# A change to a kernel

A Trainium2 kernel in Tile. Each change is traced through the code before it is run; then its result is given, and at the end why.

## The inputs

From the reference program:

~~~python
D_MODEL = 1024
BATCH = 1
SEQ = 512
DEPTH = 1
DEC_BATCH = 8
DEC_SEQ = 1
PAST_LEN = 1024
PAGE_SIZE = 128
ATT_GROUPS = ((128, 1), (512, 4), (2048, 16))
N_GROUPS = 3
ATT_HEADS = 8
ATT_HEAD_DIM = 64
ATT_WIDTH = N_GROUPS * ATT_HEADS * ATT_HEAD_DIM
ATT_OUT = ATT_HEADS * ATT_HEAD_DIM
HG_HEADS = 8
HG_DK = 128
HG_DV = D_MODEL // HG_HEADS
HG_CHUNK = 64
PEER_HEADS = 8
PEER_KEYS = 128
PEER_EXPERTS = PEER_KEYS * PEER_KEYS
PEER_TOPK = 16
PEER_QDIM = 256
PEER_HALF = PEER_QDIM // 2
PEER_BLOCK = 256
EPS = 1e-6
IN_SPLITS = (ATT_WIDTH, ATT_WIDTH, ATT_WIDTH, HG_HEADS * HG_DK, HG_HEADS * HG_DK, HG_HEADS * HG_DV, HG_HEADS * HG_DV, D_MODEL, D_MODEL)
IN_WIDTH = sum(IN_SPLITS)
IN_OFFSETS = tuple(int(o) for o in np.cumsum(IN_SPLITS)[:-1])
kernel_name = 'hybrid_dilswa_hgrn2_peer_step'
_drawn_inputs = setup_inputs
def setup_inputs(seed: int = 0) -> dict:
    key = jax.random.key(seed)
    ks = iter(jax.random.split(key, 32))
    def nrm(shape, scale=1.0):
        return jax.random.normal(next(ks), shape, jnp.float32) * scale
    def gain(shape):
        return 1.0 + 0.02 * jax.random.normal(next(ks), shape, jnp.float32)
    kv_tail = (2, ATT_HEADS, ATT_HEAD_DIM)
    return {
        'x_prompt': nrm((BATCH, SEQ, D_MODEL)),
        'x_sample': nrm((DEC_BATCH, DEC_SEQ, D_MODEL)),
        'cache_kv_w128': nrm((DEPTH, DEC_BATCH, min(ATT_GROUPS[0][0], PAST_LEN)) + kv_tail),
        'cache_kv_w512': nrm((DEPTH, DEC_BATCH, min(ATT_GROUPS[1][0], PAST_LEN)) + kv_tail),
        'cache_kv_w2048': nrm((DEPTH, DEC_BATCH, min(ATT_GROUPS[2][0], PAST_LEN)) + kv_tail),
        'state_hgrn': nrm((DEPTH, DEC_BATCH, HG_HEADS, HG_DK, HG_DV), 0.5),
        'c_prompt': nrm((BATCH, D_MODEL)),
        'c_sample': nrm((DEC_BATCH, D_MODEL)),
        'w_ada': nrm((DEPTH, D_MODEL, 6 * D_MODEL), 0.5 * D_MODEL ** -0.5),
        'b_ada': nrm((DEPTH, 6 * D_MODEL), 0.02),
        'norm1_w': gain((DEPTH, D_MODEL)),
        'norm2_w': gain((DEPTH, D_MODEL)),
        'w_in': nrm((DEPTH, D_MODEL, IN_WIDTH), D_MODEL ** -0.5),
        'q_norm_w': gain((DEPTH, ATT_HEAD_DIM)),
        'k_norm_w': gain((DEPTH, ATT_HEAD_DIM)),
        'hg_lb_logits': nrm((DEPTH + 1, HG_HEADS * HG_DK)),
        'hg_norm_w': gain((DEPTH, HG_DV)),
        'w_br_a': nrm((DEPTH, ATT_OUT, D_MODEL), ATT_OUT ** -0.5),
        'w_br_b': nrm((DEPTH, HG_HEADS * HG_DV, D_MODEL), (HG_HEADS * HG_DV) ** -0.5),
        'w_o': nrm((DEPTH, D_MODEL, D_MODEL), D_MODEL ** -0.5),
        'w_peer_q': nrm((DEPTH, D_MODEL, PEER_HEADS * PEER_QDIM), D_MODEL ** -0.5),
        'peer_subkeys': nrm((DEPTH, 2, PEER_KEYS, PEER_HALF), PEER_HALF ** -0.5),
        'peer_u': nrm((DEPTH, PEER_EXPERTS, D_MODEL), D_MODEL ** -0.5),
        'peer_v': nrm((DEPTH, PEER_EXPERTS, D_MODEL), PEER_HEADS ** -0.5),
    }
def setup_inputs(seed=0):
    import zlib
    import numpy as np
    out = dict(_drawn_inputs(seed))
    spreads = {}
    factors = {'cache_kv_w128': 5.661,
     'cache_kv_w512': 5.106,
     'cache_kv_w2048': 7.142,
     'norm1_w': 2.874,
     'norm2_w': 18.774,
     'q_norm_w': 8.0,
     'k_norm_w': 4.185,
     'hg_norm_w': 8.0}
    for name, (base, spread) in spreads.items():
        noise = np.random.default_rng([zlib.crc32(name.encode()), seed]).standard_normal(out[name].shape)
        drawn = base * np.exp(spread * noise) if base else spread * noise
        out[name] = __import__('jax').numpy.asarray(drawn.astype(out[name].dtype))
    for name, factor in factors.items():
        out[name] = (out[name] * factor).astype(out[name].dtype)
    return out
~~~

## The kernel

This version passes the check below. Parts that the changes do not touch are left out, as marked.

~~~python
from contextlib import ExitStack
from functools import partial
import numpy as np
import concourse.bass as bass
import concourse.tile as tile
from concourse import mybir
from concourse.masks import make_identity
from concourse._compat import with_exitstack
F32 = mybir.dt.float32
F32R = mybir.dt.float32r
BF16 = mybir.dt.bfloat16
I32 = mybir.dt.int32
U32 = mybir.dt.uint32
U8 = mybir.dt.uint8
AF = mybir.ActivationFunctionType
ALU = mybir.AluOpType
AX = mybir.AxisListType
PSUM = bass.MemoryType.PSUM
DRAM = bass.MemoryType.DRAM
P = 128
D = 1024
KC = D // P
NT = 512
NS = 8
N = NT + NS
NH = N // 2
EPS = 1e-6
NEG = -1.0e30
LEVELS = (64, 32, 16, 8, 4, 2, 1)
NGE = 20
NB = 3 * P
NCAND = 4 * 16 + 12 * 4
GI = 4
RAW = 4
LAG = 4
GT = ((), (0,), (1,), (2,), (3,), (4,), (5,), (6,7))
AT = (0, 0, 1, 1, 1, 1, 1, 1)
AH = (0, 1, 2)
def shape_constants():
    j = np.arange(P)
    t = np.arange(NT)
    m0 = np.full((P, 4, NT), NEG, np.float32)
    for r in range(4):
        d = (r + 4 * j)[:, None] - t[None, :]
        m0[:, r][(d >= 0) & (d <= 128)] = 0.0
    d = j[:, None] - j[None, :]
    m12 = np.full((P, 2, P), NEG, np.float32)
    m12[:, 0][d >= 0] = 0.0
    m12[:, 1][(d >= 0) & (d % 4 == 0)] = 0.0
    lv = np.zeros((P, len(LEVELS) + 2, 64), np.float32)
    s = j[:, None]
    for i, L in enumerate(LEVELS):
        q = j[j // L % 2 == 1][None, :]
        lv[:, i] = (s // (2 * L) == q // (2 * L)) & (s // L % 2 == 0)
    lv[:, -2:] = (s == j[None, :]).reshape(P, 2, 64)
    reset = np.ones((P, NT), np.float32)
    reset[:, ::P] = 0.0
    iota = np.broadcast_to(np.arange(P, dtype=np.float32), (P, P)).copy()
    bd = np.zeros((P, P), np.float32)
    bd[:64, :64] = bd[64:, 64:] = 1.0 / 64
    return {"m0": m0.reshape(P, -1), "m12": m12.reshape(P, -1), "lv": lv.reshape(P, -1),
            "reset": reset, "iota": iota, "bd": bd}
@with_exitstack
def layer(ctx, tc, A, O, K):
    nc = tc.nc
    act, dve, pool, pe, dma, dma2 = nc.scalar, nc.vector, nc.gpsimd, nc.tensor, nc.sync, nc.sync
    cp = ctx.enter_context(tc.tile_pool(name="cp", bufs=1))
    dr = ctx.enter_context(tc.tile_pool(name="dr", bufs=1, space=DRAM))
    ident = cp.tile([P, P], F32, name="ident")
    make_identity(nc, ident)
    eps = cp.tile([P, 1], F32, name="eps")
    pool.memset(eps, EPS)
    ones_d = cp.tile([P, P], F32, name="ones_d")
    pool.memset(ones_d, 1.0 / D)
    iota = cp.tile([P, P], F32, name="iota")
    cols = cp.tile([P, 84], F32, name="cols")
    modsT = cp.tile([P, 48, 10], F32, name="modsT")
    c20 = cp.tile([P, KC, 20], F32R, name="c20")
    a1 = cp.tile([P, KC, 9], F32, name="a1")
    a2 = cp.tile([P, KC, 9], F32, name="a2")
    lb = cp.tile([P, 8], F32, name="lb")
    oml = cp.tile([P, 8], F32, name="oml")
    wq8 = cp.tile([P, 1], F32, name="wq8")
    d_x = dr.tile([P, KC, N], F32, name="d_x")
    d_s = dr.tile([KC, 2, P, N], F32, name="d_s")
    d_q = dr.tile([NS, 3, 512], F32, name="d_q")
    d_kv = dr.tile([NS, 3, 2, 512], F32, name="d_kv")
    d_hv = dr.tile([8, NS, P], F32, name="d_hv")
    d_h2 = dr.tile([NS, D], F32, name="d_h2")
    d_si = dr.tile([NS, 8, 16], I32, name="d_si")
    d_sg = dr.tile([NS, 8, 16], F32, name="d_sg")
    d_G = dr.tile([NB // 32, P, P * 32], F32, name="d_G")
    def col(i):
        return cols[:, i:i + 1]
    C_B, C_N1, C_N2, C_L0, C_L1, C_Q, C_K, C_HG = 0, 48, 56, 64, 72, 80, 81, 82
    def split(hi, lo, src, eng=None):
        act.activation(hi, src, AF.Copy)
        return (eng or dve).tensor_tensor(out=lo, in0=src, in1=hi.bitcast(F32), op=ALU.subtract)
    pP = ctx.enter_context(tc.tile_pool(name="pP", bufs=2, space=PSUM))
    pA = ctx.enter_context(tc.tile_pool(name="pA", bufs=4, space=PSUM))
    wp = ctx.enter_context(tc.tile_pool(name="wp", bufs=3, side="right"))
    yb = ctx.enter_context(tc.tile_pool(name="yb", bufs=1, side="right"))
    mix = ExitStack()
    xp = mix.enter_context(tc.tile_pool(name="xp", bufs=1, side="right"))
    hs_ = ExitStack()
    fp = hs_.enter_context(tc.tile_pool(name="fp", bufs=1))
    def bank(name="pa"):
        return pA.tile([P, 512], F32, tag="pa", name=name)
    def pair_bank():
        return pP.tile([P, 2, 512], F32, tag="pp", name="pp")
    def half(ps):
        return ps[:, :, :NH]
    def two(t):
        return t.rearrange("p (s n) -> p s n", s=2)
    def yblk(name):
        return yb.tile([P, N], F32, tag="yb", name=name, bufs=6)
    def wtile(tag, dt, bufs=3):
        return wp.tile([P, KC * P], dt, tag=tag, name=tag, bufs=bufs)
    def wload(src, kc, width, eng=None):
        raw = wtile("raw", F32, RAW)
        r = raw[:, :kc * width].rearrange("p (k c) -> p k c", k=kc)
        dma.dma_start(r, src.rearrange("(k p) c -> p k c", p=P))
        hi, lo = wtile("whi", F32R), wtile("wlo", F32R)
        n = kc * width
        split(hi[:, :n], lo[:, :n], raw[:, :n], eng)
        return [x[:, :n].rearrange("p (k c) -> p k c", k=kc) for x in (hi, lo)]
    def proj(src, kc, xhi, xlo, eng=None):
        whi, wlo = wload(src, kc, P, eng)
        ps = pair_bank()
        for k in range(kc):
            first, last = k == 0, k == kc - 1
            for w, x, n in ((whi, xhi, 0), (whi, xlo, 1), (wlo, xhi, 2)):
                for s in range(2):
                    pe.matmul(ps[:, s, :NH], w[:, k, :], x[:, k, s * NH:(s + 1) * NH],
                              start=first and n == 0, stop=last and n == 2)
        return ps
    def mods(lo_s, hi_s):
        for s in range(lo_s, hi_s):
            pb = pair_bank()
            ps, pt = pb[:, 0], pb[:, 1]
            for k2 in range(2):
                whi, wlo = wload(A["w_ada"][0, k2 * 512:(k2 + 1) * 512, s * 256:(s + 1) * 256], 4, 256)
                for k in range(4):
                    kk = k2 * 4 + k
                    pe.matmul(ps[0:20, :256], c20[:, kk, :], whi[:, k, :], start=kk == 0, stop=False)
                    pe.matmul(ps[0:10, :256], c20[:, kk, 0:10], wlo[:, k, :], start=False, stop=kk == 7)
            mrow = yblk("mrow")[:20, :256]
            act.activation(mrow, ps[0:20, :256], AF.Copy)
            for i in range(2):
                pe.transpose(out=pt[:, i * 20:i * 20 + 20], in_=mrow[:, i * P:(i + 1) * P], identity=ident[:20, :20])
            p3 = pt[:, :40].rearrange("p (i n) -> p i n", i=2)
            m3 = modsT[:, 2 * s:2 * s + 2]
            dve.tensor_tensor(out=m3, in0=p3[:, :, 0:10], in1=cols[:, 2 * s:2 * s + 2, None].to_broadcast([P, 2, 10]), op=ALU.add)
            dve.tensor_tensor(out=m3, in0=p3[:, :, 10:20], in1=m3, op=ALU.add)
    def gain(a, sc0, w0):
        dve.scalar_tensor_tensor(out=a, in0=modsT[:, sc0:sc0 + 8, 0:9], scalar=1.0,
                                 in1=cols[:, w0:w0 + 8, None].to_broadcast([P, 8, 9]),
                                 op0=ALU.add, op1=ALU.mult)
    def rms_bc(src):
        ps = pair_bank()
        for c in range(KC):
            sq = yblk("sq")
            act.activation(sq, src[:, c], AF.Square)
            for s in range(2):
                pe.matmul(ps[:, s, :NH], ones_d, sq[:, s * NH:(s + 1) * NH], start=c == 0, stop=c == KC - 1)
        rs = yblk("rs")
        act.activation(two(rs), half(ps), AF.Sqrt, bias=eps)
        dve.reciprocal(rs, rs)
        return rs
    def modulate(src, rs, a, sh0, hi, lo, hs, each=None):
        dve.tensor_tensor(out=hs, in0=src[:, :, NT:], in1=rs[:, None, NT:].to_broadcast([P, KC, NS]), op=ALU.mult)
        dve.tensor_mul(hs, hs, a[:, :, 1:9])
        dve.tensor_add(hs, hs, modsT[:, sh0:sh0 + 8, 1:9])
        split(hi[:, :, NT:], lo[:, :, NT:], hs)
        for c in range(KC):
            t = yblk("t")
            dve.tensor_mul(t[:, :NT], src[:, c, :NT], rs[:, :NT])
            dve.tensor_scalar(t[:, :NT], t[:, :NT], a[:, c, 0:1], modsT[:, sh0 + c, 0:1], op0=ALU.mult, op1=ALU.add)
            split(hi[:, c, :NT], lo[:, c, :NT], t[:, :NT], pool if c % 2 else dve)
            if each:
                each(c, t)
    hT_hi = fp.tile([P, KC, N], F32R, name="hT_hi")
    hT_lo = fp.tile([P, KC, N], F32R, name="hT_lo")
    with tc.tile_pool(name="st", bufs=1) as st:
        xT = st.tile([P, KC, N], F32, name="xT")
        rows = st.tile([84, P], F32, name="rows")
# ... lines 187 to 195 left out
        c10 = st.tile([10, D], F32, name="c10")
# ... lines 197 to 199 left out
        x_tm = st.tile([P, 4, D], F32, name="x_tm")
        xs = st.tile([NS, D], F32, name="xs")
# ... lines 202 to 205 left out
        pc = bank()
        pe.transpose(out=pc[:, :84], in_=rows, identity=ident[:84, :84])
        dve.tensor_copy(cols, pc[:, :84])
        dve.tensor_scalar(wq8, col(C_Q), 0.125, None, op0=ALU.mult)
        sg = st.tile([10, D], F32, name="sg")
# ... lines 211 to 213 left out
        for c in range(KC):
            pe.transpose(out=pc[:, c * 10:c * 10 + 10], in_=sg[:, c * P:(c + 1) * P], identity=ident[:10, :10])
        cT = st.tile([P, KC, 10], F32, name="cT")
        dve.tensor_copy(cT, pc[:, :80].rearrange("p (c n) -> p c n", n=10))
        act.activation(c20[:, :, 0:10], cT, AF.Copy)
        dve.tensor_tensor(out=c20[:, :, 10:20], in0=cT, in1=c20[:, :, 0:10].bitcast(F32), op=ALU.subtract)
        mx = st.tile([P, 8], F32, name="mx")
        e0 = st.tile([P, 8], F32, name="e0")
        e1 = st.tile([P, 8], F32, name="e1")
# ... lines 223 to 232 left out
        gain(a1, 8, C_N1)
        for c in range(KC):
            pt = bank("px")
            for i in range(4):
                pe.transpose(out=pt[:, i * P:(i + 1) * P], in_=x_tm[:, i, c * P:(c + 1) * P], identity=ident)
            act.activation(xT[:, c, :NT], pt, AF.Copy)
        pt = bank("px")
        for c in range(KC):
            pe.transpose(out=pt[:, c * 8:c * 8 + 8], in_=xs[:, c * P:(c + 1) * P], identity=ident[:NS, :NS])
        dve.tensor_copy(xT[:, :, NT:], pt[:, :64].rearrange("p (c n) -> p c n", n=8))
        dma2.dma_start(d_x, xT)
        rs = rms_bc(xT)
        hs = st.tile([P, KC, NS], F32, name="hs")
        modulate(xT, rs, a1, 0, hT_hi, hT_lo, hs)
    att = xp.tile([P, 4, N], F32, name="att")
    hg = xp.tile([P, KC, N], F32, name="hg")
    ph_ = ExitStack()
    hb = ph_.enter_context(tc.tile_pool(name="hb", bufs=1))
    def hblk(name):
        return hb.tile([P, N], F32, tag="hb", name=name, bufs=12)
    def wcol(c0):
        return A["w_in"][0, :, c0:c0 + P]
    def norm_bc(x, lhsT, pl):
        sq = pl("sq")
        act.activation(sq, x, AF.Square)
        rs = pl("rs")
        for s in range(2):
            ps = bank("pn")
            pe.matmul(ps[:, :NH], lhsT, sq[:, s * NH:(s + 1) * NH], start=True, stop=True)
            act.activation(rs[:, s * NH:(s + 1) * NH], ps[:, :NH], AF.Sqrt, bias=eps)
        dve.reciprocal(rs, rs)
        return rs
    def r4(t):
        return t[:, :NT].rearrange("p (j r) -> p r j", r=4)
    with tc.tile_pool(name="at", bufs=2) as at:
        m0 = at.tile([P, 4, NT], BF16, name="m0", bufs=1)
        m12 = at.tile([P, 256], F32, name="m12", bufs=1)
        bd = at.tile([P, P], F32, name="bd", bufs=1)
        pool.dma_start(m0, K["m0"].rearrange("p (r s) -> p r s", r=4))
        dma2.dma_start(m12, K["m12"])
        dma2.dma_start(bd, K["bd"])
        kvp = (O["kv128_p"], O["kv512_p"], O["kv2048_p"])
        kvs = (O["kv128_s"], O["kv512_s"], O["kv2048_s"])
        for hp in range(4):
            q, k, v, vtm = {}, {}, {}, {}
            h2 = slice(2 * hp, 2 * hp + 2)
            for g in range(3):
                for t, dst, w in ((0, q, wq8), (1, k, col(C_K)), (2, v, None)):
                    ps = proj(wcol(t * 1536 + g * 512 + hp * P), KC, hT_hi, hT_lo)
                    x = at.tile([P, N], F32, tag="qkv", name="x", bufs=15)
                    act.activation(two(x), half(ps), AF.Copy)
                    if w is not None:
                        rs = norm_bc(x, bd, lambda n: at.tile([P, N], F32, tag=n, name=n, bufs=2))
                        dve.scalar_tensor_tensor(out=x, in0=x, scalar=w, in1=rs, op0=ALU.mult, op1=ALU.mult)
                    dst[g] = x
                vt = at.tile([P, 4, P], F32, tag=f"vt{g}", name="vt", bufs=1)
                pv = bank("pv")
                for r in range(4):
                    pe.transpose(out=pv[:, r * P:(r + 1) * P],
                                 in_=v[g][:, r * P:(r + 1) * P] if g == 0 else r4(v[g])[:, r], identity=ident)
                act.activation(vt.rearrange("p r c -> p (r c)"), pv, AF.Copy)
                vtm[g] = vt
                kt = at.tile([P, 4, P], F32, tag="kt", name="kt", bufs=1)
                pk = bank("pk")
                if g == 0:
                    pe.transpose(out=pk[:, :P], in_=k[g][:, 3 * P:4 * P], identity=ident)
                    dve.tensor_copy(kt[:, 0], pk[:, :P])
                    dma2.dma_start(kvp[g][0, 0, :, 0, h2, :], kt[:, 0].rearrange("p (h e) -> p h e", h=2))
                    dma2.dma_start(kvp[g][0, 0, :, 1, h2, :], vt[:, 3].rearrange("p (h e) -> p h e", h=2))
                else:
                    for r in range(4):
                        pe.transpose(out=pk[:, r * P:(r + 1) * P], in_=r4(k[g])[:, r], identity=ident)
                    dve.tensor_copy(kt.rearrange("p r c -> p (r c)"), pk)
                    for i, src in ((0, kt), (1, vt)):
                        dma2.dma_start(kvp[g][0, 0, :, i, h2, :].rearrange("(j r) h e -> j r (h e)", r=4), src)
                pq = bank("pq")
                for i, src in enumerate((q[g], k[g], v[g])):
                    pe.transpose(out=pq[:NS, i * P:(i + 1) * P], in_=src[:, NT:], identity=ident)
                qt = at.tile([NS, 3, P], F32, tag="qt", name="qt", bufs=2)
                dve.tensor_copy(qt.rearrange("p i c -> p (i c)"), pq[:NS, :3 * P])
                dma2.dma_start(d_q[:, g, hp * P:(hp + 1) * P], qt[:, 0])
                dma2.dma_start(d_kv[:, g, :, hp * P:(hp + 1) * P], qt[:, 1:3])
                dma2.dma_start(kvs[g][0, :, 0, :, h2, :].rearrange("b i h e -> b i (h e)"), qt[:, 1:3])
            for r in range(4):
                po = bank("po")
                for hh in range(2):
                    b = slice(64 * hh, 64 * hh + 64)
                    s0, s1 = bank("s0"), bank("s1")
                    pe.matmul(s0, r4(q[0])[b, r], k[0][b, :NT], start=True, stop=True)
                    for g in (1, 2):
                        pe.matmul(s1[:, (g - 1) * P:g * P], r4(q[g])[b, r], r4(k[g])[b, r], start=True, stop=True)
                    sm = at.tile([P, 768], F32, tag="sm", name="sm")
                    st4 = at.tile([P, 4], F32, tag="st4", name="st4", bufs=4)
                    dve.tensor_tensor_reduce(sm[:, :512], s0, m0[:, r], 1.0, NEG, op0=ALU.add, op1=ALU.max,
                                             accum_out=st4[:, 0:1])
                    dve.tensor_tensor_reduce(sm[:, 512:], s1[:, :256], m12, 1.0, NEG, op0=ALU.add, op1=ALU.max,
                                             accum_out=st4[:, 1:2])
                    dve.tensor_scalar(st4[:, 2:3], st4[:, 0:1], st4[:, 1:2], -1.0, op0=ALU.max, op1=ALU.mult)
                    act.activation(sm, sm, AF.Exp, bias=st4[:, 2:3], accum_out=st4[:, 3:4])
                    rl = at.tile([P, 1], F32, tag="rl", name="rl", bufs=4)
                    dve.reciprocal(rl, st4[:, 3:4])
                    dve.tensor_scalar(sm, sm, rl, None, op0=ALU.mult)
                    pt = at.tile([P, 768], F32, tag="pt", name="pt")
                    t0, t1 = bank("t0"), bank("t1")
                    for c in range(4):
                        pe.transpose(out=t0[:, c * P:(c + 1) * P], in_=sm[:, c * P:(c + 1) * P], identity=ident)
                    for c in range(2):
                        pe.transpose(out=t1[:, c * P:(c + 1) * P], in_=sm[:, (4 + c) * P:(5 + c) * P], identity=ident)
                    act.activation(pt[:, :512], t0, AF.Copy)
                    dve.tensor_copy(pt[:, 512:], t1[:, :256])
                    for c in range(6):
                        vv = vtm[0][:, c] if c < 4 else vtm[c - 3][:, r]
                        pe.matmul(po[b, :P], vv[:, b], pt[:, c * P:(c + 1) * P], start=c == 0, stop=c == 5)
                dve.tensor_copy(r4(att[:, hp])[:, r], po[:, :P])
            if hp == 0:
                mods(8, 24)
                gain(a2, 32, C_N2)
    def decode_attention(da, hp_):
        caches = (A["cache_kv_w128"], A["cache_kv_w512"], A["cache_kv_w2048"])
        dil, nrow = (1, 4, 16), (128, 128, 67)
        def taps(b, i, g, name):
            t = da.tile([P, 512], F32, tag="tap", name=name, bufs=3)
            n = 128 if g < 2 else 64
            src = caches[g][0, b, :, i].rearrange("(t d) h e -> t d (h e)", d=dil[g])[:, 0]
            dma2.dma_start(t[:n], src)
            if g == 2:
                dma2.dma_start(t[64:67], d_kv[b, :, i])
            return t
        sc = da.tile([P, 3, 64], F32, name="sc", bufs=1)
        for b in range(NS):
            for g in range(3):
                kt = taps(b, 0, g, "kt")
                n = nrow[g]
                qb = da.tile([P, 512], F32, tag="qb", name="qb", bufs=2)
                n0 = n if g < 2 else 64
                dma2.dma_start(qb[:n0], d_q[b:b + 1, g].to_broadcast([n0, 512]))
                if g == 2:
                    dma2.dma_start(qb[64:67], d_q[b])
                pr = da.tile([P, 512], F32, tag="pr", name="pr", bufs=1)
                pool.tensor_tensor(out=pr[:n], in0=kt[:n], in1=qb[:n], op=ALU.mult)
                dve.tensor_reduce(out=sc[:n, g, b * 8:b * 8 + 8], in_=pr[:n].rearrange("p (h e) -> p h e", h=8),
                                  op=ALU.add, axis=AX.X)
        pc = bank("pc")
        off = (0, 128, 256)
        for g in range(3):
            pe.transpose(out=pc[:64, off[g]:off[g] + nrow[g]], in_=sc[:nrow[g], g], identity=ident[:nrow[g], :nrow[g]])
        pr = da.tile([64, 323], F32, name="pr2", bufs=1)
        s4 = da.tile([64, 4], F32, name="s4", bufs=1)
        dve.tensor_copy(pr, pc[:64, :323])
        dve.tensor_reduce(out=s4[:, 0:1], in_=pr, op=ALU.max, axis=AX.X)
        dve.tensor_scalar(s4[:, 1:2], s4[:, 0:1], -1.0, None, op0=ALU.mult)
        act.activation(pr, pr, AF.Exp, bias=s4[:, 1:2], accum_out=s4[:, 2:3])
        dve.reciprocal(s4[:, 3:4], s4[:, 2:3])
        dve.tensor_scalar(pr, pr, s4[:, 3:4], None, op0=ALU.mult)
        pc = bank("pc")
        for g in range(3):
            pe.transpose(out=pc[:nrow[g], g * 64:g * 64 + 64], in_=pr[:, off[g]:off[g] + nrow[g]], identity=ident[:64, :64])
        pw = da.tile([P, 3, 64], F32, name="pw", bufs=1)
        for g in range(3):
            dve.tensor_copy(pw[:nrow[g], g], pc[:nrow[g], g * 64:g * 64 + 64])
        pav = bank("pav")
        for b in range(NS):
            vt = [taps(b, 1, g, "vt") for g in range(3)]
            for c in range(4):
                o = (c * 8 + b) * 2
                for g in range(3):
                    n = nrow[g]
                    pe.matmul(pav[:, o:o + 2], vt[g][:n, c * P:(c + 1) * P], pw[:n, g, b * 8 + 2 * c:b * 8 + 2 * c + 2],
                              start=g == 0, stop=g == 2)
        pv4 = pav[:, :64].rearrange("p (c b i) -> p c b i", c=4, b=8)
        for i in range(2):
            e = slice(64 * i, 64 * i + 64)
            dve.tensor_copy(att[e, :, NT:], pv4[e, :, :, i])
    with tc.tile_pool(name="da", bufs=2) as da, tc.tile_pool(name="hgp", bufs=2) as hp_:
        lv = hp_.tile([P, 9 * 64], U8, name="lv", bufs=1)
        reset = hp_.tile([P, NT], BF16, name="reset", bufs=1)
        ones_v = hp_.tile([P, P], F32, name="ones_v", bufs=1)
        pool.memset(ones_v, 1.0 / P)
        pool.dma_start(reset, K["reset"])
        def t2(name, bufs=None):
            return hp_.tile([P, N], F32, tag="t2", name=name, bufs=18)[:, :NT]
        w = hp_.tile([P, 9 * 64], F32, name="w", bufs=1)
        dma2.dma_start(w, K["lv"])
        dve.tensor_copy(lv, w)
        def t128(t):
            return t[:, :NT].rearrange("p (a c) -> p a c", c=P)
        def gates(c):
            for i in range(2):
                ps = proj(wcol(8704 + i * D + c * P), KC, hT_hi, hT_lo)
                y = yblk("y")
                act.activation(two(y), half(ps), AF.Sigmoid)
                dma2.dma_start(d_s[c, i], y)
        for h in range(8):
            if h == 4:
                decode_attention(da, hp_)
            def hcol(i):
                return wcol(4608 + i * D + h * P)
            ps = proj(hcol(1), KC, hT_hi, hT_lo)
            f = hblk("f")
            act.activation(two(f), half(ps), AF.Sigmoid)
            ps = proj(hcol(0), KC, hT_hi, hT_lo)
            q = hblk("q")
            act.activation(two(q), half(ps), AF.Sigmoid)
            dve.tensor_mul(two(q), two(q), half(ps))
            ps = proj(hcol(2), KC, hT_hi, hT_lo)
            v = hblk("v")
            act.activation(two(v), half(ps), AF.Copy)
            ps = proj(hcol(3), KC, hT_hi, hT_lo)
            gg = hblk("gg")
            act.activation(two(gg), half(ps), AF.Sigmoid)
            dve.tensor_mul(two(gg), two(gg), half(ps))
            dve.tensor_scalar(f, f, oml[:, h:h + 1], lb[:, h:h + 1], op0=ALU.mult, op1=ALU.add)
            k = hblk("k")
            dve.tensor_scalar(k, f, -1.0, 1.0, op0=ALU.mult, op1=ALU.add)
            lf = t2("lf", 1)
# ... lines 448 to 458 left out
            for src, dst in ((v, vt), (kd, kt)):
                pt = bank("ptm")
                for i in range(4):
                    pe.transpose(out=pt[:, i * P:(i + 1) * P], in_=src[:, i * P:(i + 1) * P], identity=ident)
                act.activation(dst, pt, AF.Copy)
            ptm = bank("pts")
            pe.transpose(out=ptm[:NS, :P], in_=v[:, NT:], identity=ident)
            vs = hp_.tile([NS, P], F32, tag="vs", name="vs")
            dve.tensor_copy(vs, ptm[:NS, :P])
# ... lines 468 to 478 left out
            dve.tensor_tensor(out=am3, in0=t128(pl), in1=lv[:, None, 448:].to_broadcast([P, 4, P]), op=ALU.mult)
            for i, L in enumerate(LEVELS):
                n = 64 // L
                w = t2("w")
# ... lines 483 to 493 left out
                def halves(t):
                    return t.rearrange("p (a n l) -> p a n l", a=4, l=L)
                mk = lv[:, i * 64:(i + 1) * 64].rearrange("p (n l) -> p n l", l=L)[:, None].to_broadcast([P, 4, n, L])
                out = a4[:, :, 1].rearrange("p (a n) l -> p a n l", a=4)
                dve.copy_predicated(out, mk, halves(pl[:, :256]))
            po = bank("po")
            state = None
            for a in range(4):
                c = slice(a * P, (a + 1) * P)
                pe.matmul(po[:, c], vt[:, c], am[:, c], start=True, stop=a == 0)
                if a:
                    pe.matmul(po[:, c], state, qb[:, c], start=False, stop=True)
                pk = bank("pkv")
                pe.matmul(pk[:, :P], kt[:, c], vt[:, c], start=True, stop=True)
                new = hp_.tile([P, P], F32, tag="state", name="state", bufs=2)
                if a:
                    dve.scalar_tensor_tensor(out=new, in0=state, scalar=eb[:, (a + 1) * P - 1:(a + 1) * P], in1=pk[:, :P],
                                             op0=ALU.mult, op1=ALU.add)
                else:
                    dve.tensor_copy(new, pk[:, :P])
                state = new
            dma2.dma_start(O["hgrn_p"][0, 0, h], state)
            ss = hp_.tile([P, NS, P], F32, tag="ss", name="ss", bufs=1)
            dma2.dma_start(ss, A["state_hgrn"][0, :, h].rearrange("b k v -> k b v"))
            vb = hp_.tile([P, NS, P], F32, tag="vb", name="vb", bufs=1)
# ... lines 519 to 526 left out
            ob = hp_.tile([P, N], F32, tag="t2", name="ob", bufs=18)
            act.activation(ob[:, :NT], po, AF.Copy)
            dve.tensor_copy(ob[:, NT:], pos[:, :NS])
            rs = norm_bc(ob, ones_v, lambda n: hp_.tile([P, N], F32, tag="t2", name=n, bufs=18))
# ... lines 531 to 535 left out
    xp2 = hs_.enter_context(tc.tile_pool(name="xp2", bufs=1))
    yp = mix.enter_context(tc.tile_pool(name="yp", bufs=1, side="right"))
    a_hi = xp2.tile([P, 4, N], F32R, name="a_hi")
    a_lo = xp2.tile([P, 4, N], F32R, name="a_lo")
    g_hi = xp2.tile([P, KC, N], F32R, name="g_hi")
    g_lo = xp2.tile([P, KC, N], F32R, name="g_lo")
    y_hi = yp.tile([P, KC, N], F32R, name="y_hi")
    y_lo = yp.tile([P, KC, N], F32R, name="y_lo")
    for c in range(4):
        split(a_hi[:, c], a_lo[:, c], att[:, c], pool if c % 2 else dve)
    for c in range(KC):
        split(g_hi[:, c], g_lo[:, c], hg[:, c], pool if c % 2 else dve)
    for c in range(KC):
        ys = []
        for i, (w, kc, hi, lo) in enumerate((("w_br_a", 4, a_hi, a_lo), ("w_br_b", 8, g_hi, g_lo))):
            y = yblk("y")
            dma2.dma_start(y, d_s[c, i])
# ... lines 553 to 558 left out
    lp2 = ctx.enter_context(tc.tile_pool(name="lp2", bufs=1))
    h_hi = lp2.tile([P, KC, N], F32R, name="h_hi")
    h_lo = lp2.tile([P, KC, N], F32R, name="h_lo")
    h3 = lp2.tile([P, D], F32, name="h3")
    accs = lp2.tile([P, KC, NS], F32, name="accs")
    sel3 = lp2.tile([P, 3, 8, 16], F32, name="sel3")
    idx3 = lp2.tile([P, P], I32, name="idx3")
    one = lp2.tile([P, 1], F32, name="one")
    pool.memset(one, 1.0)
    idxT = lp2.tile([P, NS], I32, name="idxT")
    sgT = lp2.tile([P, NS], F32, name="sgT")
    dots = lp2.tile([P, NS], F32, name="dots")
    d3 = lp2.tile([P, P], F32, name="d3")
    tks = ExitStack()
    tk = tks.enter_context(tc.tile_pool(name="tk", bufs=1))
    lps = ExitStack()
    lp = lps.enter_context(tc.tile_pool(name="lp", bufs=1))
    xT = lp.tile([P, KC, N], F32, name="x1T")
    dma.dma_start(xT, d_x)
    for c in range(KC):
        ps = proj(A["w_o"][0, :, c * P:(c + 1) * P], KC, y_hi, y_lo)
        y = yblk("y")
        act.activation(two(y), half(ps), AF.Copy)
        dve.scalar_tensor_tensor(out=xT[:, c, :NT], in0=y[:, :NT], scalar=modsT[:, 16 + c, 0:1], in1=xT[:, c, :NT],
                                 op0=ALU.mult, op1=ALU.add)
# ... lines 584 to 587 left out
    ep = early.enter_context(tc.tile_pool(name="ep", bufs=1, side="right"))
    rs = rms_bc(xT)
    hs = lp.tile([P, KC, NS], F32, name="hs")
    p3 = pair_bank()
    def third(c, t):
        pe.transpose(out=p3[:, c // 4, c % 4 * P:(c % 4 + 1) * P], in_=t[:, NB:NT], identity=ident)
    modulate(xT, rs, a2, 24, h_hi, h_lo, hs, third)
    dve.tensor_copy(h3.rearrange("p (s n) -> p s n", s=2), p3)
    dma2.dma_start(d_x, xT)
    h2s = lp.tile([NS, D], F32, name="h2s")
    for i in range(2):
        pt = bank("pt")
        for c in range(4):
            pe.transpose(out=pt[:NS, c * P:(c + 1) * P], in_=hs[:, i * 4 + c], identity=ident)
        dve.tensor_copy(h2s[:, i * 512:(i + 1) * 512], pt[:NS])
    dma2.dma_start(d_h2, h2s)
    lps.close()
    tk1s = ExitStack()
    tk1 = tk1s.enter_context(tc.tile_pool(name="tk1", bufs=1))
    sk = tk1.tile([P, 2, P], F32, name="sk")
    skT = tk.tile([P, 2, P], F32, name="skT")
    dma.dma_start(sk, A["peer_subkeys"][0].rearrange("p k e -> k p e"))
    pt = bank("pt")
    for p in range(2):
        pe.transpose(out=pt[:, p * P:(p + 1) * P], in_=sk[:, p], identity=ident)
    dve.tensor_copy(skT, pt[:, :256].rearrange("q (p k) -> q p k", p=2))
    ut, ges = {}, {}
    def flip(i):
# ... lines 616 to 618 left out
        for c0 in range(0, D, w):
            pt = bank("pt")
            for c in range(0, w, P):
                pe.transpose(out=pt[:, c:c + P], in_=ur[:, c0 + c:c0 + c + P], identity=ident)
            if i <= NGE:
                t = yblk("t")[:, :w]
                act.activation(t, pt, AF.Copy)
                pt = t
            split(u_hi[:, c0:c0 + w], u_lo[:, c0:c0 + w], pt, pool if i <= NGE else dve)
        ut[i] = [x.rearrange("p (k c) -> p k c", k=KC) for x in (u_hi, u_lo)]
    def dense(i):
        u_hi, u_lo = ut.pop(i)
        ph = bank("ph")
        for k in range(KC):
            for n, (w, x) in enumerate(((u_hi, h_hi), (u_hi, h_lo), (u_lo, h_hi))):
                pe.matmul(ph[:, :NB], w[:, k], x[:, k, :NB], start=k == 0 and n == 0, stop=k == KC - 1 and n == 2)
        ges[i] = ge = ep.tile([P, NB], F32, tag="ge", name="ge", bufs=NGE) if i < NGE else yblk("ge")[:, :NB]
        act.activation(ge, ph[:, :NB], AF.Gelu_apprx_tanh)
    done = [0, 0]
    def ahead(n):
        for _ in range(n):
            while done[0] < min(P, done[1] + 2):
                flip(done[0])
                done[0] += 1
            dense(done[1])
            done[1] += 1
    def best16(n, x, vals, idx, size, tag, pools=None):
        y = (pools or tk1).tile([P, size], F32, tag=tag, name="y", bufs=2)
        dve.max(out=vals[:, 0:8], in_=x)
        dve.max_index(out=idx[:, 0:8], in_max=vals[:, 0:8], in_values=x)
        dve.match_replace(out=y[:n], in_to_replace=vals[:, 0:8], in_values=x, imm_value=-3.0e38)
        dve.max(out=vals[:, 8:16], in_=y[:n])
        dve.max_index(out=idx[:, 8:16], in_max=vals[:, 8:16], in_values=y[:n])
    def candidates(out, v1, v2, n, T):
        for a0, na, nb, o in ((0, 4, 16, 0), (4, 12, 4, 64)):
            dve.tensor_tensor(out=out[:, :, o:o + na * nb].rearrange("p t (a b) -> p t a b", b=nb),
                              in0=v1[:, :, a0:a0 + na, None].to_broadcast([n, T, na, nb]),
                              in1=v2[:, :, None, :nb].to_broadcast([n, T, na, nb]), op=ALU.add)
    def resolve(n, H, pos_, ix_, out, pools, bufs):
        pp = pools.tile([P, 2, H, 16], U32, tag=f"pp{H}", name="pp", bufs=bufs)
        pf = pools.tile([P, 4, H, 16], F32, tag=f"pf{H}", name="pf", bufs=bufs)
        far = pools.tile([P, H, 16], U8, tag=f"far{H}", name="far", bufs=bufs)
        dve.tensor_scalar(far[:n], pos_, 64, None, op0=ALU.is_ge)
        for p, (near, away) in enumerate(((4, 2), (15, 3))):
            op = ALU.bitwise_and if p else ALU.logical_shift_right
            e3 = pools.tile([P, H, 16, 16], BF16, tag=f"e3{H}", name="e3", bufs=2 * bufs)
            dve.tensor_scalar(pp[:n, 0], pos_, near, None, op0=op)
            dve.tensor_scalar(pp[:n, 1], pos_, away, None, op0=op)
            dve.tensor_copy(pf[:n, p], pp[:n, 0])
            dve.tensor_scalar(pf[:n, 2], pp[:n, 1], 0.0 if p else -12.0, None, op0=ALU.add)
            dve.copy_predicated(pf[:n, p], far[:n], pf[:n, 2])
            dve.tensor_copy(pf[:n, 3], ix_(p))
# ... lines 671 to 674 left out
    def weights(n, H, top_, out, pools):
        sm = pools.tile([P, 2, H], F32, tag=f"sm{H}", name="sm")
        dve.tensor_tensor(out=out, in0=top_, in1=top_[:, :, 0:1].to_broadcast([n, H, 16]), op=ALU.subtract)
        act.activation(out, out, AF.Exp)
        dve.tensor_reduce(out=sm[:n, 0], in_=out, op=ALU.add, axis=AX.X)
        dve.reciprocal(sm[:n, 1], sm[:n, 0])
        dve.tensor_tensor(out=out, in0=out, in1=sm[:n, 1, :, None].to_broadcast([n, H, 16]), op=ALU.mult)
    sel = tk.tile([P, 3, 4, 8, 16], F32, name="sel")
    top = tk.tile([P, 4, 8, 16], F32, name="top")
    ssel = tk.tile([64, 3, 1, 16], F32, name="ssel")
    qs = tk.tile([P, 2, 8, NS], F32, name="qs")
    sval = tk.tile([64, 2, 16], F32, name="sval")
    six = tk.tile([64, 2, 16], U32, name="six")
    stop_ = tk.tile([64, 1, 16], F32, name="stop_")
    spos = tk.tile([64, 1, 16], U32, name="spos")
    for h in range(8):
        val = tk1.tile([P, 4, 2, 16], F32, tag="val", name="val", bufs=2)
        ix = tk1.tile([P, 4, 2, 16], U32, tag="ix", name="ix", bufs=2)
        pos = tk1.tile([P, 4, 16], U32, tag="pos", name="pos", bufs=2)
        for p in range(2):
            ps = proj(A["w_peer_q"][0, :, (2 * h + p) * P:(2 * h + p + 1) * P], KC, h_hi, h_lo, pool)
            q = yblk("q")
            act.activation(two(q), half(ps), AF.Copy)
            dve.tensor_copy(qs[:, p, h], q[:, NT:])
            pt = bank("pt")
            for t in range(4):
                pe.matmul(pt[:, t * P:(t + 1) * P], q[:, t * P:(t + 1) * P], skT[:, p], start=True, stop=True)
            sc = tk1.tile([P, NT], F32, tag="sc", name="sc", bufs=2)
            act.activation(sc, pt, AF.Copy)
            for t in range(4):
                best16(P, sc[:, t * P:(t + 1) * P], val[:, t, p], ix[:, t, p], P, "y1")
        cand = tk1.tile([P, 4, NCAND], F32, tag="cand", name="cand", bufs=2)
# ... lines 707 to 715 left out
    def gather(tab, idx):
        t = sp.tile([P, D], F32, tag="gat", name="gat", bufs=6)
        pool.indirect_dma_start(out=t, out_offset=None, in_=A[tab][0], in_offset=bass.IndirectOffsetOnAxis(ap=idx, axis=0))
        return t
    def chosen_rows():
        dve.scalar_tensor_tensor(out=idx3, in0=sel3[:, 1].rearrange("p h k -> p (h k)"), scalar=128.0,
                                 in1=sel3[:, 2].rearrange("p h k -> p (h k)"), op0=ALU.mult, op1=ALU.add)
        pt = bank("pt")
        for p in range(2):
            pe.matmul(pt[:64, p * P:(p + 1) * P], qs[:, p].rearrange("e h b -> e (h b)"), skT[:, p], start=True, stop=True)
        sc = tk.tile([P, 2 * P], F32, name="sc")
        act.activation(sc[:64], pt[:64, :256], AF.Copy)
        for p in range(2):
            best16(64, sc[:64, p * P:(p + 1) * P], sval[:, p], six[:, p], P, "s1", tk)
        cand = tk.tile([P, 1, NCAND], F32, name="scand")
# ... lines 731 to 734 left out
        sidx = tk.tile([64, 16], I32, name="sidx")
# ... lines 736 to 741 left out
    with tc.tile_pool(name="gp", bufs=1) as gp:
        for t in range(3):
# ... lines 744 to 746 left out
            for i in range(3):
                pe.transpose(out=pt[:, i * P:(i + 1) * P], in_=sel[:, i, t].rearrange("p h k -> p (h k)"), identity=ident)
            selT = tk.tile([P, 3, P], F32, tag="selT", name="selT", bufs=2)
            act.activation(selT.rearrange("p i n -> p (i n)"), pt[:, :384], AF.Copy)
            for b0 in range(0, P, 32):
                stage = gp.tile([P, P, 32], F32, tag="stage", name="stage", bufs=2)
                for n0 in range(0, 32, 8):
                    pg = pair_bank().rearrange("p s n -> p (s n)")
                    for j in range(8):
                        n = b0 + n0 + j
                        oa = gp.tile([P, P], F32, tag="oa", name="oa", bufs=16)
                        ob = gp.tile([P, P], F32, tag="ob", name="ob", bufs=16)
# ... lines 759 to 762 left out
                        elif who == "p":
                            pool.tensor_scalar(ob, iota, selT[:, 1, n:n + 1], None, op0=ALU.is_equal)
                        else:
                            act.activation(ob, iota, AF.Abs, bias=selT[:, 1, n:n + 1], scale=-1.0)
                            act.activation(ob, ob, AF.Relu, bias=one, scale=-1.0)
                        pe.matmul(pg[:, j * P:(j + 1) * P], oa, ob, start=True, stop=True)
                    act.activation(stage[:, :, n0:n0 + 8].rearrange("p i n -> p n i"), pg.rearrange("p (n i) -> p n i", n=8), AF.Copy)
                if b0 // 32 in AH:
                    ahead(1)
# ... lines 772 to 777 left out
    def later(f, lag=LAG):
        pend.append(f)
        while len(pend) > lag:
            pend.pop(0)()
    def samples():
        def dot(b, ug, hb):
            dve.scalar_tensor_tensor(out=hb, in0=ug, scalar=1.0, in1=hb, op0=ALU.mult, op1=ALU.mult,
                                     accum_out=dots[:, b:b + 1])
        def weigh():
            act.activation(dots, dots, AF.Gelu_apprx_tanh)
            dve.tensor_mul(dots, dots, sgT)
        def add(b, vg):
            pacc = bank("pacc")
            for c in range(KC):
                pe.matmul(pacc[:, c:c + 1], vg[:, c * P:(c + 1) * P], dots[:, b:b + 1], start=True, stop=True)
            dve.tensor_copy(accs[:, :, b], pacc[:, :KC])
        for b in range(NS):
            hb = sp.tile([P, D], F32, tag="gat", name="hb", bufs=6)
# ... lines 796 to 803 left out
    def last_tile():
        junk = sp.tile([P, D], BF16, name="junk", bufs=1)
        nb = 16
        def dot(s, ug):
            dve.scalar_tensor_tensor(out=junk, in0=ug, scalar=1.0, in1=h3, op0=ALU.mult, op1=ALU.mult,
                                     accum_out=d3[:, s:s + 1])
            if s % nb == nb - 1:
                sl = slice(s + 1 - nb, s + 1)
                act.activation(d3[:, sl], d3[:, sl], AF.Gelu_apprx_tanh)
                dve.tensor_mul(d3[:, sl], d3[:, sl], g3[:, sl])
        def add(s, vg):
            if s == 0:
                dve.tensor_scalar(acc3, vg, d3[:, 0:1], None, op0=ALU.mult)
            else:
                dve.scalar_tensor_tensor(out=acc3, in0=vg, scalar=d3[:, s:s + 1], in1=acc3, op0=ALU.mult, op1=ALU.add)
        for su in range(P + nb + LAG):
# ... lines 820 to 826 left out
    def chain():
        yield from samples()
        yield from last_tile()
    sparse = chain()
    n_sparse = 2 * NS + P + 16 + LAG
    vp = ctx.enter_context(tc.tile_pool(name="vp", bufs=2))
    acc = vp.tile([P, KC, NB], F32, name="acc", bufs=1)
    def b32(t):
        return t.rearrange("p (b n) -> p b n", n=32)
    cs, vs, gts = {}, {}, {}
    CL = dve
    def hidden(i):
        ge = ges.pop(i)
        g = i // GI
        if i % GI == 0:
            gts[g] = vp.tile([P, NB // 32, GI * 32], F32, tag="gt", name="gt", bufs=2)
            dma.dma_start(gts[g], d_G[:, :, i * 32:(i + GI) * 32].rearrange("b p x -> p b x"))
        dve.tensor_mul(b32(ge), b32(ge), gts[g][:, :, (i % GI) * 32:(i % GI + 1) * 32])
        c_hi = vp.tile([P, NB], F32R, tag="chi", name="chi", bufs=GI + 1)
        c_lo = vp.tile([P, NB], F32R, tag="clo", name="clo", bufs=GI + 1)
        last = split(c_hi, c_lo, ge, CL)
        if i % 2 == 0:
            vr = vp.tile([P, 2, D], F32, tag="vr", name="vr", bufs=3)
# ... lines 850 to 853 left out
    def out_group(g):
        for c in range(0, KC, 2):
            v_hi = vp.tile([P, GI, 2 * P], F32R, tag="vhi", name="vhi", bufs=2)
            v_lo = vp.tile([P, GI, 2 * P], F32R, tag="vlo", name="vlo", bufs=2)
            for m in range(0, GI, 2):
                last = split(v_hi[:, m:m + 2], v_lo[:, m:m + 2], vs[g][m // 2][:, :, c * P:(c + 2) * P], pool)
            po = pair_bank()
            for j in range(2):
                for m in range(GI):
                    for n, (a, b) in enumerate(((0, 0), (0, 1), (1, 0))):
                        pe.matmul(po[:, j, :NB], (v_hi, v_lo)[a][:, m, j * P:(j + 1) * P], cs[g][m][b],
                                  start=m == 0 and n == 0, stop=m == GI - 1 and n == 2)
            if g == 0:
                dve.tensor_copy(acc[:, c:c + 2], po[:, :, :NB])
            else:
                dve.tensor_tensor(out=acc[:, c:c + 2], in0=po[:, :, :NB], in1=acc[:, c:c + 2], op=ALU.add)
            if c in (2, 6):
                advance(last)
    started = False
    steps = [0, 0]
    def advance(ins):
        if started:
            steps[0] += 1
            with tc.issue_after(ins.ins):
                while steps[1] < n_sparse and steps[1] < n_sparse * steps[0] / n_steps:
                    next(sparse, None)
                    steps[1] += 1
    n_steps = (P - 6 - NGE) * 3 // 2
    for i in range(P):
# ... lines 883 to 886 left out
        if i == NGE:
            early.close()
            sp = ctx.enter_context(tc.tile_pool(name="sp", bufs=1, side="right"))
            acc3 = sp.tile([P, D], F32, name="acc3")
# ... lines 891 to 894 left out
    for c in range(KC):
        x = sp.tile([P, D], F32, tag="gat", name="x", bufs=6)
        dma.dma_start(x[:, :N], d_x[:, c])
        pt = bank("pt")
        pe.transpose(out=pt[:, :P], in_=acc3[:, c * P:(c + 1) * P], identity=ident)
        g2 = modsT[:, 40 + c, 0:1]
        dve.scalar_tensor_tensor(out=x[:, NB:NT], in0=pt[:, :P], scalar=g2, in1=x[:, NB:NT], op0=ALU.mult, op1=ALU.add)
# ... lines 902 to 904 left out
        pt = bank("pt")
        for t in range(4):
            pe.transpose(out=pt[:, t * P:(t + 1) * P], in_=x[:, t * P:(t + 1) * P], identity=ident)
        yo = wtile("raw", F32, RAW)
        act.activation(yo[:, :NT], pt, AF.Copy)
        ps = bank("ps")
        pe.transpose(out=ps[:NS, :P], in_=x[:, NT:N], identity=ident)
        dve.tensor_copy(yo[:NS, NT:NT + P], ps[:NS, :P])
        cc = slice(c * P, (c + 1) * P)
        dma.dma_start(O["y_prompt"][0, :, cc].rearrange("(t p) d -> p t d", p=P), yo[:, :NT].rearrange("p (t d) -> p t d", t=4))
        dma.dma_start(O["y_sample"][:, 0, cc], yo[:NS, NT:NT + P])
_INS = ["x_prompt", "x_sample", "cache_kv_w128", "cache_kv_w512", "cache_kv_w2048", "state_hgrn", "c_prompt", "c_sample",
        "w_ada", "b_ada", "norm1_w", "norm2_w", "w_in", "q_norm_w", "k_norm_w", "hg_lb_logits", "hg_norm_w", "w_br_a",
        "w_br_b", "w_o", "w_peer_q", "peer_subkeys", "peer_u", "peer_v"]
_OUTS = [("y_prompt", (1, 512, 1024)), ("y_sample", (8, 1, 1024)), ("kv128_p", (1, 1, 128, 2, 8, 64)),
# ... lines 920 to 922 left out
def kernel(**inputs):
    import concourse.bacc as _bacc
    from concourse.bass_utils import run_bass_kernel_spmd as _run
    nc = _bacc.Bacc("TRN2", target_bir_lowering=False, num_devices=1)
    arrays, A, O, K = {}, {}, {}, {}
    for name in _INS:
        a = np.ascontiguousarray(inputs[name])
        arrays["in_" + name] = a
        A[name] = nc.dram_tensor("in_" + name, a.shape, mybir.dt.from_np(a.dtype), kind="ExternalInput").ap()
    for name, a in shape_constants().items():
        arrays["c_" + name] = a
        K[name] = nc.dram_tensor("c_" + name, a.shape, mybir.dt.from_np(a.dtype), kind="ExternalInput").ap()
    for name, shape in _OUTS:
        O[name] = nc.dram_tensor("out_" + name, shape, F32, kind="ExternalOutput").ap()
# ... lines 937 to 941 left out
~~~

## The check

Each version is built for the chip and then run in the instruction-level simulator with its race detector on. The run must end, and the outputs must be finite and agree with the reference within bounds. A version can fail by a data race, a semaphore race, a deadlock, NaN or inf, wrong values, a read of memory that it has not written, or a refusal by the build. The simulator fills memory that was never written with NaN and refuses most reads of bytes that still belong to an earlier tile. Tile gives a tile its slot at its first write; tiles of one tag take their slots in the order in which the code first writes them, while other ready work may be reordered; a deadlock over slots is found when the kernel is built. The race detector takes semaphore waits and drains, with what follows from them, as order. Queue order serves between TensorE's matmuls and transposes, except in the row-tile case below; on another engine it does not order a compute instruction's write after an earlier compute instruction's read, whatever the distance. It also counts as data races, when nothing orders them, two engines on one PSUM bank and 32-partition quadrant, reads included; two matmuls from different row tiles of one tiling mode into one bank and quadrant; and two Pool instructions in which different Q7 cores both read or both write the same 16 partitions, the cores being counted from each operand's start partition. A wait on an engine's compute instruction covers its earlier compute instructions. Most reads of SBUF or PSUM bytes last written under another tensor's name are refused, padding included.

## Change 1, to the kernel above

~~~diff
--- before.py
+++ after.py
@@ -31,6 +31,7 @@
 NB = 3 * P
 NCAND = 4 * 16 + 12 * 4
 GI = 4
+SPANS = ((0, 0, 64, 256), (0, 32, 96, 320), (64, 64, 128, 416), (64, 96, 128, 480))
 RAW = 4
 LAG = 4
 GT = ((), (0,), (1,), (2,), (3,), (4,), (5,), (6,7))
@@ -332,17 +333,19 @@
                     rl = at.tile([P, 1], F32, tag="rl", name="rl", bufs=4)
                     dve.reciprocal(rl, st4[:, 3:4])
                     dve.tensor_scalar(sm, sm, rl, None, op0=ALU.mult)
-                    pt = at.tile([P, 768], F32, tag="pt", name="pt")
+                    pt = at.tile([P, 544], F32, tag="pt", name="pt")
                     t0, t1 = bank("t0"), bank("t1")
-                    for c in range(4):
-                        pe.transpose(out=t0[:, c * P:(c + 1) * P], in_=sm[:, c * P:(c + 1) * P], identity=ident)
                     for c in range(2):
-                        pe.transpose(out=t1[:, c * P:(c + 1) * P], in_=sm[:, (4 + c) * P:(5 + c) * P], identity=ident)
-                    act.activation(pt[:, :512], t0, AF.Copy)
-                    dve.tensor_copy(pt[:, 512:], t1[:, :256])
-                    for c in range(6):
-                        vv = vtm[0][:, c] if c < 4 else vtm[c - 3][:, r]
-                        pe.matmul(po[b, :P], vv[:, b], pt[:, c * P:(c + 1) * P], start=c == 0, stop=c == 5)
+                        pe.transpose(out=t0[:, c * P:(c + 1) * P], in_=sm[:, (4 + c) * P:(5 + c) * P], identity=ident)
+                    for c, (k0, j0, j1, o) in enumerate(SPANS):
+                        to = t0[:, o:o + j1 - k0] if c < 2 else t1[:, o - 416:o - 352]
+                        pe.transpose(out=to, in_=sm[k0:j1, c * P:(c + 1) * P], identity=ident[k0:j1, k0:j1])
+                    act.activation(pt[:, :416], t0[:, :416], AF.Copy)
+                    dve.tensor_copy(pt[:, 416:], t1[:, :P])
+                    for c in range(2):
+                        pe.matmul(po[b, :P], vtm[c + 1][:, r, b], pt[:, c * P:(c + 1) * P], start=c == 0, stop=False)
+                    for c, (k0, j0, j1, o) in enumerate(SPANS):
+                        pe.matmul(po[b, j0:j1], vtm[0][:, c, b], pt[:, o + j0 - k0:o + j1 - k0], start=False, stop=c == 3)
                 dve.tensor_copy(r4(att[:, hp])[:, r], po[:, :P])
             if hp == 0:
                 mods(8, 24)
~~~

### Trace

**Step 1. The diff, hunk by hunk.**
- Hunk 1 adds `SPANS`, four tuples `(k0, j0, j1, o)`.
- Hunk 2a shrinks the SBUF tile `pt` (tag "pt", pool `at`, 2 bufs) from 768 to 544 columns.
- Hunk 2b sends the group 1 and 2 transposes to `t0[:, 0:256]` and cuts the four group 0 transposes to rows `sm[k0:j1]`, into `t0` (c<2) or `t1` (c≥2), both tag "pa".
- Hunk 2c copies `t0[:, :416]` on ScalarE and `t1[:, :P]` on VectorE into `pt`.
- Hunk 2d reorders the six matmuls into `po[b]`: groups 1 and 2 first at full width, then four partial-column matmuls with `start=False`.

**Step 2. Do the spans hold every non-zero probability of group 0?**
The mask is `d = (r + 4*j) - t`, open where `0 <= d <= 128`. Row j of `sm` is query token r+4j, and key chunk c holds t in [128c, 128c+127]. A row needs chunk c when r+4j lies in [128c, 128c+255].
- c=0: tokens 0..255, so j in 0..63 for every r. The span is j0=0, j1=64.
- c=1: tokens 128..383, j in 32..95 (r=0, j=32 gives 128; r=3, j=95 gives 383). The span is 32..96.
- c=2: tokens 256..511, j in 64..127. The span is 64..128.
- c=3: tokens 384..511, j in 96..127. The span is 96..128.

Outside the spans `sm` is exp(-1e30 − max) = 0, so the dropped products were zeros. The arithmetic is unchanged apart from summation order.

**Step 3. Transpose shapes and destinations.**
The input `sm[k0:j1, c*P:(c+1)*P]` has j1−k0 partitions and 128 columns, so the output has 128 partitions and j1−k0 columns.
- c=0: `sm[0:64]`, `ident[0:64,0:64]`, out `t0[:, 256:320]`.
- c=1: `sm[0:96]`, `ident[0:96,0:96]`, out `t0[:, 320:416]`.
- c=2: `sm[64:128]`, `ident[64:128,64:128]`, out `t1[:, 0:64]` (416−416 to 416−352).
- c=3: `sm[64:128]`, same identity, out `t1[:, 64:128]` (480−416 to 480−352).

Widths match: 64, 96, 64, 64. Input and identity start on the same partition, 0 or 64. The Trainium skill, "TensorE: Matmul & The Clock Gate", states that the row tile position must equal the operands' SBUF start partition at 0, 32, 64 or 96; both starts qualify. The score matmuls on `r4(q[0])[b, r]` with b = 64:128 already use that start, and the page's rule is what makes it legal.

**Step 4. Are the copied bytes all written?**
`t0[:, :416]` is covered by 0:128, 128:256, 256:320 and 320:416, on all 128 partitions. `t1[:, :128]` is covered by 0:64 and 64:128. `pt` gets 416 + 128 = 544 columns, its full size. Both banks stay within 512 fp32 columns. ScalarE reads `t0` and VectorE reads `t1`, two live tiles in two banks, so those reads cannot collide.

**Step 5. The moving operands read from `pt`.**
The slice is `pt[:, o+j0-k0 : o+j1-k0]`.
- c=0: 256:320, queries 0..63, out `po[b, 0:64]`.
- c=1: 352:416; column 320 is query 0, so 352 is query 32, out `po[b, 32:96]`.
- c=2: 416:480, `t1` columns 0:64, queries 64..127, out `po[b, 64:128]`.
- c=3: 480+32 = 512 to 544, `t1` columns 96:128, the second half of the c=3 transpose, queries 96..127, out `po[b, 96:128]`.

Each pairs with `vtm[0][:, c, b]`, value chunk c in natural token order, as `vt` is built for g == 0. `vtm[c+1][:, r, b]` pairs with `pt[:, c*P:(c+1)*P]`, which came from `sm[:, (4+c)*P:...]`, the score of group c+1. The pairing matches the old `vtm[c-3][:, r]` for c = 4, 5.

**Step 6. Does accumulation in `po` survive the partial writes?**
The first matmul has `start=True` and writes `po[b, 0:128]`. The Trainium skill, "PSUM — Partial Sum Buffer", states that such a matmul clears the written-bits of the bank on the quadrants it writes and sets them on its own columns. For hh=0 these are quadrants 0–1, and for hh=1 quadrants 2–3. All later matmuls address columns inside 0:128 on the same partitions and find the bits set, so they add. hh=1's start leaves hh=0's finished sums alone. The only `stop=True` covers columns 96:128. The same page says the last-matmul flag has no effect on hardware. Whether the builder demands a full-width stop, the Trainium skill does not say.

**Step 7. Row tiles within one bank and iteration.**
The suspicion: do transposes from row 0 and row 64 share a bank? `t0` receives only inputs starting at partition 0 (K=128, 128, 64, 96). `t1` receives two transposes, both starting at partition 64 with K=64, which is one row tile. The `if c < 2` split keeps the row-0 K=64 transpose away from the row-64 ones. The `po` matmuls all have K=128 from partition 0.

**Step 8. Row tiles across slot reuse.**
Tag "pa" has 4 slots. `po` holds one for the r trip, and `s0`, `s1`, `t0`, `t1` rotate over three.
- In hh=0, `t1` (row 64) takes a slot last written by an hh=0 score matmul (row 0, K=64) or an earlier tile. A slot is reusable only after the tile's release, which depends on all accessors. For a score tile that includes the `tensor_tensor_reduce` on VectorE, which waited on the matmul's semaphore, so the order is a chain of waits.
- In hh=1, `t0`'s c=0 transpose (row 0, K=64) may reuse a bank written by `s0` or `s1` at row 64. The same VectorE read stands between them.
- The next `s0` at row 0 may reuse the slot of `t1`. Its release follows `dve.tensor_copy(pt[:, 416:], t1[:, :P])`, which waited on both transposes.

Every PSUM tile here has a reader on another engine, so no cross-row reuse rests on queue order alone.

**Step 9. Slots, space and removed waits.**
The allocation sequence of "pa" is unchanged except that `t0` is still first written before `t1`. At `t1`'s first write the live tiles are `po` and `t0`; `s0` and `s1` were read before `sm` existed. No slot cycle arises. `pt` shrinks by 896 bytes per buffer. `sm` is still read only by TensorE transposes after the final `tensor_scalar`, so its release dependency remains. The final copy of `po[:, :P]` reads bytes that both hh groups wrote.

**Step 10. Weighing.**
Coverage, indices, written bytes and accumulation all close. The riskiest new access is the pair of row-64 transposes beside the row-0 K=64 transpose, closed by `to = t0[...] if c < 2 else t1[...]` and, across reuse, by the release after the VectorE copy. The residual risk is a builder rule on the partial-width stop or the 96-row transpose. The forecast is a pass.

Verdict before the run: it passes the check (chance of passing: 85 in 100).

### Result

The version passed the check.

## Why change 1 passed

A near version failed with a data race:

~~~text
PsumBankConflict: PSUM bank conflict (core 0): PE WRITE(t0_1270) and the earlier PE WRITE(t0_1270) both use PSUM bank 7, partitions 0-31, and nothing orders them: the earlier instruction is PE instruction #747 and engine PE is only synchronized with PE instructions through #722. PSUM collision: two Tensor Engine matmuls from different row tiles (stationary operands at SBUF partitions 0 and 64, tiling mode 64x128) write the same PSUM bank quadrant (partitions 0-127 and 0-127) without ordering. The PE array runs different row tiles of one tiling mode concurrently; on trn2 this is NRT error 1004 (PSUM_COLLISION) at 4 or more fp32 columns per matmul and silently wrong sums at 1-2 columns.
[cut]
~~~

From that version to this one:

~~~diff
--- before.py
+++ after.py
@@ -32,5 +32,5 @@
 NCAND = 4 * 16 + 12 * 4
 GI = 4
-SPANS = ((0, 0, 64, 256), (0, 32, 96, 320), (64, 64, 128, 416), (96, 96, 128, 480))
+SPANS = ((0, 0, 64, 256), (0, 32, 96, 320), (64, 64, 128, 416), (64, 96, 128, 480))
 RAW = 4
 LAG = 4
@@ -334,12 +334,13 @@
                     dve.reciprocal(rl, st4[:, 3:4])
                     dve.tensor_scalar(sm, sm, rl, None, op0=ALU.mult)
-                    pt = at.tile([P, 512], F32, tag="pt", name="pt")
-                    t0 = bank("t0")
+                    pt = at.tile([P, 544], F32, tag="pt", name="pt")
+                    t0, t1 = bank("t0"), bank("t1")
                     for c in range(2):
                         pe.transpose(out=t0[:, c * P:(c + 1) * P], in_=sm[:, (4 + c) * P:(5 + c) * P], identity=ident)
                     for c, (k0, j0, j1, o) in enumerate(SPANS):
-                        pe.transpose(out=t0[:, o:o + j1 - k0], in_=sm[k0:j1, c * P:(c + 1) * P],
-                                     identity=ident[k0:j1, k0:j1])
-                    act.activation(pt, t0, AF.Copy)
+                        to = t0[:, o:o + j1 - k0] if c < 2 else t1[:, o - 416:o - 352]
+                        pe.transpose(out=to, in_=sm[k0:j1, c * P:(c + 1) * P], identity=ident[k0:j1, k0:j1])
+                    act.activation(pt[:, :416], t0[:, :416], AF.Copy)
+                    dve.tensor_copy(pt[:, 416:], t1[:, :P])
                     for c in range(2):
                         pe.matmul(po[b, :P], vtm[c + 1][:, r, b], pt[:, c * P:(c + 1) * P], start=c == 0, stop=False)
~~~

The likeliest break was the four trimmed group 0 transposes. `sm[0:64]` (c=0) and `sm[64:128]` (c=2) both have 64 rows but start at partitions 0 and 64, so they are different row tiles. The deciding rule is in the message and in the Trainium skill, "PSUM — Partial Sum Buffer": writes from different row tiles of one tiling mode into one bank and quadrant are not ordered by TensorE's queue and collide.

The near version put every transpose into the single `t0 = bank("t0")`. Its message reports two PE writes to `t0_1270` in bank 7, from stationary operands at partitions 0 and 64, tiling mode 64x128. Those starts match c=0 (columns 256:320) and c=2 (columns 416:480). Disjoint columns gave no protection.

The line `to = t0[:, o:o + j1 - k0] if c < 2 else t1[:, o - 416:o - 352]` keeps it right. `t0` receives only inputs starting at partition 0, and `t1` only inputs starting at 64.

The last span's `k0` also moved from 96 to 64. That makes c=3 a 64-row transpose on the same row tile as c=2, and the matmul skips its first 32 columns through `o + j0 - k0` = 512. No run of a version with `t1` but `k0` = 96 is shown. The pass comes from the simulator; the chip was not run.

The trace in hindsight. One detail is false. Steps 8 and 9 count `po` as holding a slot for the whole r trip and as live at `t1`'s first write, but a tile gets its slot at its first write, and for hh=0 `po` is first written only after both copies into `pt`. The error overcounts the live tiles and does not touch the verdict. Step 7 decided it: it sorted the transposes by start partition and named the `if c < 2` split as what keeps the row-0 64-row transpose apart from the row-64 ones, the start partitions 0 and 64 that the near version's message names. Step 8 extended the check to slot reuse. Its choice of which slot each tile reuses was a guess, but the closing argument holds for any slot. The result settles the two doubts left in steps 6 and 10: the build accepts a `stop=True` covering only columns 96:128 and the 96-row transpose. No step rested on left-out lines.

To carry over. When a change trims transposes or matmuls to sub-ranges of partitions, list each one's start partition and row count per PSUM bank. Check that no bank and 32-partition quadrant receives writes from two row tiles of one tiling mode with only TensorE queue order between them.
